# Decoder block: recurrent and attention mixers, cross-attention, routed experts, MLP

A Trainium2 kernel in Tile, and a series of changes to it. Each change is traced through the code, then its result is given.

The kernel keeps the residual `hT` and the high and low parts `XH` and `XL` of the projection input in SBUF and runs the projections as three matmuls per block over split fp32r operands. `Stream` loads weight chunks in a fixed order through four `raw` buffers and splits each into `hi` and `lo` tiles, three of each, which `take` hands to the matmuls. `Chains` steps generators such as `norm_chain` and `setup` between projection units, and `evac` holds results back while the chain named by `gate` is live. Matmul outputs go to one-bank PSUM tiles of tag `mm` or `at`, from `psA`, then `psD`, then `psB`, each used after the previous one is closed. The scheduler records each tile's reads and writes and makes the semaphore waits from them, and a slot is handed on when its tile's last access is done.

## The inputs

The reference program's inputs, by name, type and shape:

~~~text
x: float32 [1, 256, 1024]
mem: float32 [1, 256, 1024]
g_mix: float32 [1, 1024]
w_in: float32 [1, 1024, 2312]
conv_w: float32 [1, 4, 512]
conv_b: float32 [1, 512]
b_igate: float32 [1, 4]
b_fgate: float32 [1, 4]
g_mhead: float32 [1, 512]
sinks: float32 [1, 8]
w_out: float32 [1, 1024, 1024]
g_cross: float32 [1, 1024]
g_mem: float32 [1, 1024]
w_xq: float32 [1, 1024, 1024]
w_xk: float32 [1, 1024, 1024]
w_xv: float32 [1, 1024, 1024]
w_xo: float32 [1, 1024, 1024]
g_ffn: float32 [1, 1024]
w_pq: float32 [1, 1024, 2048]
sub_keys1: float32 [1, 128, 128]
sub_keys2: float32 [1, 128, 128]
expert_down: float32 [1, 16384, 1024]
expert_up: float32 [1, 16384, 1024]
g_final: float32 [1024]
p_2: float32 [1, 1, 256, 256]
norm_mix_2: float32 [1, 1024]
w_in_2: float32 [1, 1024, 8208]
gla_gate_w2_2: float32 [1, 16, 512]
gla_gate_b_2: float32 [1, 512]
gla_out_norm_2: float32 [1, 4, 256]
moba_q_norm_2: float32 [1, 128]
moba_k_norm_2: float32 [1, 128]
w_branch_a_2: float32 [1, 1024, 1024]
w_branch_b_2: float32 [1, 1024, 1024]
w_out_2: float32 [1, 1024, 1024]
norm_mlp_2: float32 [1, 1024]
w_up_2: float32 [1, 1024, 4096]
w_down_2: float32 [1, 4096, 1024]
norm_ple_2: float32 [1, 1024]
w_ple_gate_2: float32 [1, 1024, 1024]
w_ple_2: float32 [1, 256, 1024]
~~~

## The kernel

This version passes the check below. Parts that the changes do not touch are left out, as marked.

~~~python
from contextlib import ExitStack
import numpy as np
import concourse.bass as bass
import concourse.tile as tile
from concourse import mybir
from concourse._compat import with_exitstack
import concourse._compat as _compat
def _quiet(msg, *args, **kwargs):
    pass
_compat.warn_once_per_call_stack = _quiet
_compat.log.warn_once_per_call_stack = _quiet
FT = mybir.dt.float32
FR = mybir.dt.float32r
I32 = mybir.dt.int32
BF = mybir.dt.bfloat16
U32 = mybir.dt.uint32
AF = mybir.ActivationFunctionType
OP = mybir.AluOpType
AX = mybir.AxisListType
PSUM = bass.MemoryType.PSUM
EPS = 1e-6
NEG = -1.0e30
COLS = {}
_n = 0
for _name, _w in (("g_mix", 8), ("g_mem", 8), ("g_cross", 8), ("g_ffn", 8), ("g_final", 8), ("norm_mix", 8),
                  ("norm_mlp", 8), ("norm_ple", 8), ("conv_w", 16), ("conv_b", 4), ("gate_b", 4)):
    COLS[_name] = (_n, _n + _w)
    _n += _w
NCOL = _n
ROWS = {}
# ... lines 31 to 34 left out
NROW = _n
CHUNKS = {}
# ... lines 37 to 43 left out
NCHUNK = _n
class Stream:
    def __init__(self, nc, raw, split, order, depth, ahead):
        self.nc, self.raw, self.split = nc, raw, split
        self.order, self.depth, self.ahead = order, depth, ahead
        self.loaded = self.cut = self.taken = 0
        self.raws, self.parts = {}, {}
        self.pattern = ()
    def load(self, upto):
        while self.loaded < min(upto, len(self.order)):
            t = self.raw.tile([128, 1024], FT, tag="raw", name="raw")
            self.nc.sync.dma_start(t, self.order[self.loaded][1])
            self.raws[self.loaded] = t
            self.loaded += 1
    def cut_upto(self, upto):
        while self.cut < min(upto, len(self.order)):
            self.load(self.cut + self.depth)
            c = self.cut
            raw = self.raws.pop(c)
            hi = self.split.tile([128, 1024], FR, tag="hi", name="hi")
            lo = self.split.tile([128, 1024], FR, tag="lo", name="lo")
            first, second = self.pattern[c % len(self.pattern)]
            if first == "V":
                self.nc.vector.tensor_copy(hi, raw)
            else:
                self.nc.scalar.copy(hi, raw)
            (self.nc.vector if second == "V" else self.nc.gpsimd).tensor_tensor(lo, raw, hi, op=OP.subtract)
            self.parts[c] = (hi, lo)
            self.cut += 1
    def take(self, name, kept=0):
        assert self.order[self.taken][0] == name, (self.order[self.taken][0], name)
        self.cut_upto(self.taken + self.ahead - kept)
        c = self.taken
        self.taken += 1
        return self.parts.pop(c)
class Chains:
    def __init__(self):
        self.out, self.live = set(), {}
        self.gate, self.held = None, []
    def start(self, name, gen):
        self.live[name] = [gen, 0]
    def _step(self, name):
        ch = self.live[name]
        try:
            ch[1] = next(ch[0])
        except StopIteration:
            del self.live[name]
            self.out.add(name)
    def evac(self, name, fns):
        self.held.append((name, fns))
        self.flush()
        self.tick()
    def flush(self):
        while self.held and self.gate not in self.live:
            name, fns = self.held.pop(0)
            for fn in fns:
                fn()
            self.out.add(name)
    def tick(self):
        for name in list(self.live):
            ch = self.live[name]
            if isinstance(ch[1], str):
                if ch[1] not in self.out:
                    continue
                ch[1] = 0
            elif ch[1] > 1:
                ch[1] -= 1
                continue
            self._step(name)
        self.flush()
    def finish(self, name):
        while name in self.live:
            w = self.live[name][1]
            assert not isinstance(w, str) or w in self.out, (name, w)
            self._step(name)
        self.flush()
@with_exitstack
def block_kernel(ctx, tc, xT, memT, pT, wst, dwn, upw, keysT, gate_w2, cols, rows, out, dbg=None):
    nc = tc.nc
    V, A, G, T = nc.vector, nc.scalar, nc.gpsimd, nc.tensor
    ctx.enter_context(tc.manual_schedule())
    const = ctx.enter_context(tc.tile_pool(name="const", bufs=1))
    rawp = ctx.enter_context(tc.tile_pool(name="rawp", bufs=4))
    splitp = ctx.enter_context(tc.tile_pool(name="splitp", bufs=3))
    resid = ctx.enter_context(tc.tile_pool(name="resid", bufs=1))
# ... lines 129 to 131 left out
    for s in seq:
        if s == "DOWN":
            order += [(f"down{j}", dwn[j]) for j in range(128)]
        elif s == "UP":
            order += [(f"upw{j}", upw[:, j]) for j in range(128)]
        else:
            a, b = CHUNKS[s]
            order += [(f"{s}{i}", wst[a + i]) for i in range(b - a)]
    ws = Stream(nc, rawp, splitp, order, 4, 3)
    ws.pattern = ("AV", "AG")
    ch = Chains()
    ch.gate = "norm"
    hT = resid.tile([128, 8, 256], FT)
    XH = resid.tile([128, 8, 256], FR)
    XL = resid.tile([128, 8, 256], FR)
    colt = const.tile([128, NCOL], FT)
    nc.scalar.dma_start(colt, cols)
    xv_ = xT.rearrange("(k p) t -> p k t", p=128)
    for i in range(4):
        nc.sync.dma_start(hT[:, 2 * i:2 * i + 2], xv_[:, 2 * i:2 * i + 2])
        if i == 1:
            ws.load(1)
    ws.load(4)
    jp = const.tile([128, 128], FT)
    G.iota(jp, pattern=[[1, 128]], base=0, channel_multiplier=-1, allow_small_or_imprecise_dtypes=True)
    iota = const.tile([128, 128], FT)
    G.iota(iota, pattern=[[1, 128]], base=0, channel_multiplier=0, allow_small_or_imprecise_dtypes=True)
    ident = const.tile([128, 128], FT)
    V.tensor_scalar(ident, jp, 0.0, None, op0=OP.is_equal)
    ones = const.tile([128, 128], FT)
    V.memset(ones, 1.0)
    gfm = const.tile([128, 8], FT)
    gf2 = const.tile([128, 8], FT)
    rn = const.tile([128, 4], FT)
    nwm = const.tile([128, 16], FT)
    nwi = const.tile([128, 16], I32)
    nww = const.tile([128, 16], FT)
    acc = resid.tile([128, 256], FT)
    Rb = resid.tile([128, 256], FT)
    def col(name, i=0):
        a, _ = COLS[name]
        return colt[:, a + i:a + i + 1]
    V.tensor_tensor(gfm, colt[:, COLS["g_final"][0]:COLS["g_final"][1]],
                    colt[:, COLS["norm_mix"][0]:COLS["norm_mix"][1]], op=OP.mult)
    gfin = colt[:, COLS["g_final"][0]:COLS["g_final"][1]]
    V.tensor_tensor(gf2, gfin, gfin, op=OP.mult)
    def bank(pool, tag, **kw):
        return pool.tile([128, 512], FT, tag=tag, name=tag, bufs={'mm': 4, 'at': 4}[tag], **kw)
    def flat2(ap):
        return ap if len(ap.shape) == 2 else ap.rearrange("p a b -> p (a b)")
    def rsqrt(y, a, scale):
        m = nwm[:, 0:a.shape[1]]
        V.tensor_scalar(m, a, scale, EPS, op0=OP.mult, op1=OP.add)
        newton(y, m)
    def newton(y, m):
        n = m.shape[1]
        i, w = nwi[:, 0:n], nww[:, 0:n]
        V.tensor_scalar(i, m.bitcast(I32), 1, None, op0=OP.logical_shift_right)
        V.tensor_scalar(y.bitcast(I32), i, -1.0, float(0x5F3759DF), op0=OP.mult, op1=OP.add)
        for _ in range(3):
            V.tensor_tensor(w, y, y, op=OP.mult)
            V.scalar_tensor_tensor(w, m, -0.5, w, op0=OP.mult, op1=OP.mult)
            V.scalar_tensor_tensor(y, w, 1.5, y, op0=OP.add, op1=OP.mult)
    def parts(n, src, g, hi, lo):
        A.activation(hi[:, n], src[:, n], AF.Copy, scale=g)
        V.scalar_tensor_tensor(lo[:, n], src[:, n], g, hi[:, n], op0=OP.mult, op1=OP.subtract)
    def squares(n, src, sq, total=None, eng=None, **kw):
        total = acc if total is None else total
        if n == 0:
            A.activation(total, src[:, n], AF.Square, **kw)
        else:
            q = sq.tile([128, 256], FT, tag="sq", name="sq", bufs=2)
            A.activation(q, src[:, n], AF.Square, **kw)
            (eng or G).tensor_tensor(total, total, q, op=OP.add)
    def prep(n, src, g, hi, lo, sq, total=None, eng=None):
        parts(n, src, g, hi, lo)
        squares(n, src, sq, total, eng)
    def spread(pool, tag, nat, dst, tmp):
        ps = bank(pool, tag)[:, 0:256]
        for tb in range(2):
            T.matmul(ps[:, tb * 128:tb * 128 + 128], lhsT=ones, rhs=tmp[:, tb], start=True, stop=True)
        A.copy(dst, ps)
    def norm_chain(pool, tag, work, nat, dst, total=None, wait=0, gap=1):
        if wait:
            yield wait
        total = acc if total is None else total
        ps = bank(pool, tag)
        for tb in range(2):
            T.matmul(ps[:, tb:tb + 1], lhsT=total[:, tb * 128:tb * 128 + 128], rhs=ones[:, 0:1], start=True, stop=True)
        rsqrt(nat, ps[:, 0:2], 1.0 / 1024)
        dg = work.tile([128, 2, 128], FT, tag="dg", name="dg")
        for tb in range(2):
            V.tensor_scalar(dg[:, tb], ident, nat[:, tb:tb + 1], None, op0=OP.mult)
        yield gap
        spread(pool, tag, nat, dst, dg)
    def mm3(ps, wh, wl, xh, xl, start, stop):
        T.matmul(ps, lhsT=wh, rhs=xh, start=start, stop=False)
        T.matmul(ps, lhsT=wh, rhs=xl, start=False, stop=False)
        T.matmul(ps, lhsT=wl, rhs=xh, start=False, stop=stop)
    def unit_T(pool, name, xs, evac, ks=range(8), needs=()):
        for c in needs:
            ch.finish(c)
        wh, wl = ws.take(name)
        ps = bank(pool, "mm")[:, :256]
        for i, kd in enumerate(ks):
            mm3(ps, wh[:, kd * 128:kd * 128 + 128], wl[:, kd * 128:kd * 128 + 128], xs[0][:, kd], xs[1][:, kd],
                i == 0, i == 7)
        ch.evac(name, [lambda: evac(ps)])
    def unit_N(pool, names, xs, evac, n=512, needs=()):
        for c in needs:
            ch.finish(c)
        pss = [bank(pool, "mm")[:, :n] for _ in range(2)]
        per = 1024 // n
        for c, name in enumerate(names):
            wh, wl = ws.take(name)
            for k in range(per):
                kd = c * per + k
# ... lines 249 to 257 left out
    def cut(hi, lo, src):
        A.copy(hi, src)
        V.tensor_tensor(lo, src, hi, op=OP.subtract)
    def times(dst):
        return lambda ps: V.tensor_tensor(dst, ps, Rb, op=OP.mult)
    def add_and_prep(n, gname, work):
        def evac(ps):
            V.tensor_tensor(hT[:, n], ps, hT[:, n], op=OP.add)
            prep(n, hT, col(gname, n), XH, XL, work)
        return evac
    xs = (XH, XL)
    with ExitStack() as es:
        wk = es.enter_context(tc.tile_pool(name="wk", bufs=1))
        psA = es.enter_context(tc.tile_pool(name="psA", bufs=4, space=PSUM))
        rowt = wk.tile([128, 528], FT)
        nc.scalar.dma_start(rowt, bass.AP(tensor=rows.tensor, offset=rows.offset, ap=[[0, 128], [1, 528]]))
        memt = wk.tile([128, 8, 256], FT, tag="t8", name="memt")
        for n in range(8):
            prep(n, hT, col("g_mix", n), XH, XL, wk, eng=V)
            if n == 3:
                ws.cut_upto(1)
        ws.cut_upto(2)
        tri = wk.tile([128, 128], FT)
        V.tensor_scalar(tri, jp, 0.0, None, op0=OP.is_ge)
        maskA = wk.tile([128, 384], FT)
        V.tensor_scalar(maskA[:, 0:128], jp, 0.0, NEG, op0=OP.is_gt, op1=OP.mult)
        V.tensor_scalar(maskA[:, 128:256], jp, 0.0, NEG, op0=OP.is_le, op1=OP.mult)
        V.tensor_copy(maskA[:, 256:384], maskA[:, 0:128])
        sel = wk.tile([4, 4, 128], FT)
        V.tensor_copy(sel, ident[0:4, 0:4, None].to_broadcast([4, 4, 128]))
        rx = rn[:, 0:2]
        ch.start("norm", norm_chain(psA, "at", wk, rx, Rb, wait=1))
        memh = wk.tile([128, 8, 256], FR)
        meml = wk.tile([128, 8, 256], FR)
        accm = wk.tile([128, 256], FT)
        Rm = wk.tile([128, 256], FT)
        rm = wk.tile([128, 2], FT)
        def mem_chain():
            yield "aq0"
            nc.sync.dma_start(memt, memT.rearrange("(k p) t -> p k t", p=128))
            yield "mq1"
            for n in range(8):
                prep(n, memt, col("g_mem", n), memh, meml, wk, total=accm)
                yield 1
            yield 1
            yield from norm_chain(psA, "at", wk, rm, Rm, total=accm, gap=2)
        ch.start("mem", mem_chain())
        av = wk.tile([128, 2, 128], FT)
        gz = wk.tile([128, 2, 8], FT)
        em = wk.tile([128, 2, 4], FT)
        rs = wk.tile([128, 2, 4], FT)
        E = wk.tile([128, 4, 384], FT)
        cin = wk.tile([128, 4, 259], FT)
        V.memset(cin[:, :, 0:3], 0.0)
        cv = wk.tile([128, 4, 256], FT)
        v1 = wk.tile([128, 2, 4, 130], FT)
        G.memset(v1[:, :, :, 128:130], 1.0)
        gs = wk.tile([128, 2, 512], FT)
        mixh = wk.tile([128, 8, 256], FR, tag="mixh", name="mixh")
        mixl = wk.tile([128, 8, 256], FR, tag="mixl", name="mixl")
        def mlstm():
            yield "avg1"
            zf = gz[:, :, 4:8]
            lf = wk.tile([128, 2, 4], FT)
            tg = wk.tile([128, 2, 4], FT)
            bs = wk.tile([128, 2, 4], FT)
            V.scalar_tensor_tensor(tg, zf, -1.0, zf, op0=OP.mult, op1=OP.min)
            A.activation(tg, tg, AF.Exp)
            A.activation(tg, tg, AF.Ln, bias=1.0)
            V.scalar_tensor_tensor(lf, zf, 0.0, tg, op0=OP.min, op1=OP.subtract)
            yield 2
            bps = bank(psA, "at")
            T.matmul(bps[:, 0:4], lhsT=tri, rhs=lf[:, 0], start=True, stop=True)
            T.matmul(bps[:, 4:8], lhsT=ones, rhs=lf[:, 0], start=True, stop=False)
            T.matmul(bps[:, 4:8], lhsT=tri, rhs=lf[:, 1], start=False, stop=True)
            V.tensor_copy(bs, bps[:, 0:8].rearrange("p (a b) -> p a b", a=2))
            V.tensor_tensor(rs, gz[:, :, 0:4], bs, op=OP.subtract)
            yield 1
            rps = bank(psA, "at")
            for tb in range(2):
                T.transpose(rps[0:4, tb * 128:tb * 128 + 128], rs[:, tb], ident)
            rT = wk.tile([4, 256], FT)
            V.tensor_copy(rT, rps[0:4, 0:256])
            mT = wk.tile([4, 256], FT)
# ... lines 342 to 346 left out
            V.tensor_tensor(em, mps[:, 0:8].rearrange("p (a b) -> p a b", a=2), bs, op=OP.add)
            A.activation(em, em, AF.Exp, scale=-1.0)
            for hp in range(2):
                mb = bank(psA, "at")
# ... lines 351 to 353 left out
                for i in range(2):
                    h = 2 * hp + i
                    V.tensor_scalar(E[:, h, 0:256], mb[:, i * 256:i * 256 + 256], rs[:, 0, h:h + 1], 0.0,
                                    op0=OP.subtract, op1=OP.max)
                    V.tensor_scalar(E[:, h, 256:384], mb[:, i * 256 + 128:i * 256 + 256], rs[:, 1, h:h + 1], 0.0,
                                    op0=OP.subtract, op1=OP.max)
                yield 1
            A.activation(E, E, AF.Exp, scale=-1.0)
            for c0 in (0, 256):
                G.affine_select(E[:, :, c0:c0 + 128], E[:, :, c0:c0 + 128], pattern=[[0, 4], [1, 128]],
# ... lines 364 to 370 left out
            W = wk.tile([128, 4, 384], FT)
# ... lines 372 to 381 left out
            hm = wk.tile([128, 2, 512], FT)
            den = wk.tile([128, 8], FT)
            ssq = wk.tile([128, 8], FT)
            rh = wk.tile([128, 8], FT)
            num = wk.tile([128, 2, 4, 129], FT)
            for tb in range(2):
                for hp in range(2):
# ... lines 389 to 399 left out
                    for i in range(2):
                        h = 2 * hp + i
                        scr = wk.tile([128, 128], FT, tag="scr", name="scr")
                        A.activation(scr, num[:, tb, h, 0:128], AF.Square,
                                     accum_out=ssq[:, tb * 4 + h:tb * 4 + h + 1])
                yield 1
# ... lines 406 to 432 left out
        akT = wk.tile([128, 256], FT)
        aqT = wk.tile([128, 4, 256], FT)
        spans = ((0, 128), (128, 384))
        def window():
            sA = wk.tile([128, 8, 384], FT, tag="t12", name="sA")
            mxA = wk.tile([128, 8, 2], FT)
            esk = wk.tile([128, 8, 2], FT)
            smA = wk.tile([128, 8, 2], FT)
# ... lines 441 to 467 left out
            for b in range(5):
# ... lines 469 to 482 left out
                if b < 4:
                    for h in (b, b + 4):
# ... lines 485 to 487 left out
                        pas[h] = wk.tile([128, 384], FT, tag="pA", name="pA", bufs=2)
                        A.copy(pas[h], tp)
                    yield 1
        def ev_avg(tb, ps):
            A.activation(av[:, tb], ps[:, 0:128], AF.Copy, scale=rx[:, tb:tb + 1])
            V.scalar_tensor_tensor(gz[:, tb], ps[:, 128:136], rx[:, tb:tb + 1], rowt[:, 0:8], op0=OP.mult, op1=OP.add)
        def ev_conv(ps, b):
            V.tensor_tensor(cin[:, b, 3:259], ps, Rb, op=OP.mult)
            c0 = COLS["conv_w"][0] + 4 * b
            V.tensor_scalar(cv[:, b], cin[:, b, 0:256], colt[:, c0:c0 + 1], col("conv_b", b), op0=OP.mult, op1=OP.add)
            for j in range(1, 4):
                V.scalar_tensor_tensor(cv[:, b], cin[:, b, j:j + 256], colt[:, c0 + j:c0 + j + 1], cv[:, b],
                                       op0=OP.mult, op1=OP.add)
        def ev_mo(tb, ps):
            A.activation(gs[:, tb], ps, AF.Sigmoid, scale=rx[:, tb:tb + 1])
            G.tensor_tensor(gs[:, tb], gs[:, tb], rowt[:, 16:528], op=OP.mult)
# ... lines 504 to 519 left out
        kxT = wk.tile([128, 8, 256], FT)
        vx = wk.tile([128, 2, 1024], FT)
# ... lines 522 to 529 left out
        qx = wk.tile([128, 8, 256], FT, tag="t8", name="qx")
        oh = wk.tile([128, 8, 256], FR, tag="mixh", name="oh")
        ol = wk.tile([128, 8, 256], FR, tag="mixl", name="ol")
        P = wk.tile([128, 4, 2, 256], FT, tag="t12", name="P")
        PT = wk.tile([128, 4, 2, 256], FT)
        def cross():
            mx = wk.tile([128, 4, 2], FT)
            sm = wk.tile([128, 4, 2], FT)
# ... lines 538 to 585 left out
    with ExitStack() as es:
        big = es.enter_context(tc.tile_pool(name="big", bufs=1))
        eD = es.enter_context(ExitStack())
        psD = eD.enter_context(tc.tile_pool(name="psD", bufs=4, space=PSUM))
        cb = big.tile([128, 128, 256], FT)
        e1T = big.tile([128, 256], FT)
        e2T = big.tile([128, 256], FT)
        gT = big.tile([128, 256], FT)
# ... lines 594 to 596 left out
        def carve(shape, dt=FT):
            nonlocal base
            n = int(np.prod(shape[1:]))
            ap = flat[:, base:base + n]
            base += n
            if dt is not FT:
                ap = ap.bitcast(dt)
            if len(shape) == 3:
                ap = ap.rearrange("p (a b) -> p a b", a=shape[1])
            elif len(shape) == 4:
                ap = ap.rearrange("p (a b c) -> p a b c", a=shape[1], b=shape[2])
            return ap
        kt = carve([128, 2, 128])
        nc.sync.dma_start(kt, keysT.rearrange("p (a n) -> p a n", a=2))
# ... lines 611 to 626 left out
        class _Dg:
            @staticmethod
            def tile(*a, **k):
                return dgt
        ch.start("norm", norm_chain(psD, "at", _Dg, rn[:, 0:2], Rb))
        for n in range(16):
            unit_T(psD, f"pq{n}", xs, times(qh[:, n]))
        def scores(tb, q4):
            ps = bank(psD, "at")
            for i in range(4):
                hh = q4 * 4 + i
                T.matmul(ps[:, i * 128:i * 128 + 128], lhsT=qh[:, hh, tb * 128:tb * 128 + 128], rhs=kt[:, hh % 2],
                         start=True, stop=True)
            return ps
        held = {}
        for n in range(10):
            if n < 8:
                V.scalar_tensor_tensor(xn[:, n], hT[:, n], col("g_ffn", n), Rb, op0=OP.mult, op1=OP.mult)
                A.copy(XH[:, n], xn[:, n])
                held[n] = scores(n // 4, n % 4)
            if 0 < n < 9:
                V.tensor_tensor(XL[:, n - 1], xn[:, n - 1], XH[:, n - 1], op=OP.subtract)
            if n > 1:
                A.copy(sc[:, (n - 2) // 4, (n - 2) % 4 * 4:(n - 2) % 4 * 4 + 4],
# ... lines 651 to 653 left out
        def top16(vals, idx, src, scratch):
            V.max(vals[:, 0:8], src)
            V.max_index(idx[:, 0:8], vals[:, 0:8], src)
            V.match_replace(scratch, vals[:, 0:8], src, -3.0e38)
            V.max(vals[:, 8:16], scratch)
            V.max_index(idx[:, 8:16], vals[:, 8:16], scratch)
        def routing():
# ... lines 661 to 663 left out
            for tb in range(2):
# ... lines 665 to 669 left out
                for h in range(8):
# ... lines 671 to 673 left out
                    yield 1
                V.tensor_tensor(e3, ts, ts[:, :, 0:1].to_broadcast([128, 8, 16]), op=OP.subtract)
                A.activation(ee, ee, AF.Exp)
                V.tensor_reduce(sm8, e3, axis=AX.X, op=OP.add)
# ... lines 678 to 701 left out
        def hots(t):
            o = big.tile([128, 2, 128], FT, tag="ring", name="ring", bufs=8)
            V.tensor_scalar(o[:, 0], iota, e1T[:, t:t + 1], None, op0=OP.is_equal)
            V.tensor_scalar(o[:, 1], iota, e2T[:, t:t + 1], gT[:, t:t + 1], op0=OP.is_equal, op1=OP.mult)
            return o
        def gating():
            yield "routing"
# ... lines 709 to 728 left out
        def ev_down(ps, j):
            t = front["t"]
            if t < 256:
                A.activation(cb[:, j, t:256], ps[:, t:256], AF.Gelu)
            if t > 0:
                A.activation(ps[:, 0:t], ps[:, 0:t], AF.Gelu)
                V.tensor_tensor(cb[:, j, 0:t], ps[:, 0:t], cb[:, j, 0:t], op=OP.mult)
            front["j"] = j + 1
        ch.start("routing", routing())
        ch.start("gating", gating())
        ws.pattern = ("AG", "AG", "AG", "AV")
        for j in range(128):
            if "routing" in ch.out:
                ws.pattern = ("AG",)
            unit_T(psD, f"down{j}", xs, lambda ps, j=j: ev_down(ps, j), needs=("routing",) if j == J0 else ())
        ch.finish("gating")
        ws.pattern = ("AV", "AG")
        coefs = {}
        def coef(j):
            hi, lo = (big.tile([128, 256], FR, tag="ring", name="ring", bufs=8) for _ in range(2))
            A.copy(hi, cb[:, j])
            V.tensor_tensor(lo, cb[:, j], hi, op=OP.subtract)
            coefs[j] = hi, lo
        eD.close()
        psB = ctx.enter_context(tc.tile_pool(name="psB", bufs=4, space=PSUM))
        sums = [bank(psB, "at") for i in range(3)] + [bank(psB, "mm")]
        coef(0)
        coef(1)
        def up(j, w, n):
            o = sums[n // 2][:, (n % 2) * 256:(n % 2) * 256 + 256]
            wh, wl = (x[:, n * 128:n * 128 + 128] for x in w)
            ch, cl = coefs[j]
            T.matmul(o, lhsT=wh, rhs=ch, start=j == 0 and n % 2 == 0, stop=False)
            T.matmul(o, lhsT=wh, rhs=cl, start=False, stop=False)
            T.matmul(o, lhsT=wl, rhs=ch, start=False, stop=j == 127 and n % 2 == 1)
        for j in range(126):
            coef(j + 2)
            w = ws.take(f"upw{j}")
            for n in range(8):
                up(j, w, n)
        last = [ws.take("upw126"), ws.take("upw127", 1)]
        sq1, sq2 = (flat[:, o:o + 2048].rearrange("p (k t) -> p k t", k=8) for o in (0, 2048))
        def both(i):
            k2 = slice(2 * i, 2 * i + 2)
            A.activation(sq1[:, k2], hT[:, k2], AF.Square)
            for n in (2 * i, 2 * i + 1):
                A.activation(sq2[:, n], hT[:, n], AF.Square, scale=col("g_final", n))
        def total(i):
            V.tensor_tensor(sq1[:, 0:2], sq1[:, 0:2], sq1[:, 2 * i:2 * i + 2], op=OP.add)
            G.tensor_tensor(sq2[:, 0:2], sq2[:, 0:2], sq2[:, 2 * i:2 * i + 2], op=OP.add)
        ws.pattern = ("AV",)
        for i in range(4):
            for n in (2 * i, 2 * i + 1):
                for j in range(2):
                    up(126 + j, last[j], n)
            k2 = slice(2 * i, 2 * i + 2)
            V.tensor_tensor(hT[:, k2], sums[i].rearrange("p (a t) -> p a t", a=2), hT[:, k2], op=OP.add)
            for n in (2 * i, 2 * i + 1):
                A.activation(XH[:, n], hT[:, n], AF.Copy, scale=gfm[:, n:n + 1])
            for n in (2 * i - 2, 2 * i - 1) if i < 3 else (4, 5, 6, 7):
                if n >= 0:
                    V.scalar_tensor_tensor(XL[:, n], hT[:, n], gfm[:, n:n + 1], XH[:, n], op0=OP.mult,
                                           op1=OP.subtract)
            if i < 2:
                both(i)
        ws.cut_upto(ws.taken + 3)
        for i in range(2, 4):
            both(i)
        for i in range(1, 4):
            total(i)
        V.tensor_tensor(sq1[:, 0], sq1[:, 0], sq1[:, 1], op=OP.add)
        G.tensor_tensor(sq2[:, 0], sq2[:, 0], sq2[:, 1], op=OP.add)
        acc1, acc2 = sq1[:, 0], sq2[:, 0]
        if dbg:
            dbg("h3", hT)
    with ExitStack() as es:
        wk = es.enter_context(tc.tile_pool(name="wk2", bufs=1))
        psA = psB
        R1 = wk.tile([128, 256], FT)
        rowt = wk.tile([128, 1280], FT)
        w2 = wk.tile([16, 512], FT)
        rr = wk.tile([128, 2], FT)
        dg = wk.tile([128, 2, 2, 128], FT, tag="dg", name="dg")
        def norms():
            yield 2
            ps = bank(psA, "at")
            for i, a in enumerate((acc1, acc2)):
                for tb in range(2):
                    T.matmul(ps[:, 2 * i + tb:2 * i + tb + 1], lhsT=a[:, tb * 128:tb * 128 + 128], rhs=ones[:, 0:1],
                             start=True, stop=True)
            m = nwm[:, 0:4]
            V.tensor_scalar(m[:, 0:2], ps[:, 0:2], 1.0 / 1024, EPS, op0=OP.mult, op1=OP.add)
            V.tensor_scalar(m[:, 2:4], m[:, 0:2], EPS, None, op0=OP.mult)
            V.scalar_tensor_tensor(m[:, 2:4], ps[:, 2:4], 1.0 / 1024, m[:, 2:4], op0=OP.mult, op1=OP.add)
            newton(rn, m)
            r1 = rn[:, 0:2]
            V.tensor_copy(rr, rn[:, 2:4])
            for tb in range(2):
                V.tensor_scalar(dg[:, 0, tb], ident, rr[:, tb:tb + 1], None, op0=OP.mult)
            yield 1
            spread(psA, "at", rr, Rb, dg[:, 0])
        def stream():
            yield "norms"
# ... lines 832 to 838 left out
            for n in range(8):
                V.scalar_tensor_tensor(hT[:, n], hT[:, n], col("g_final", n), R1, op0=OP.mult, op1=OP.mult)
                if n % 2:
                    yield 1
# ... lines 843 to 845 left out
        rst = wk.tile([128, 16, 64], FT, tag="t12", name="rst")
        amask = wk.tile([128, 128], U32)
        tq = wk.tile([128, 128], FT)
        kg = wk.tile([128, 128], FT)
        lrT = wk.tile([16, 256], FT)
        gl = wk.tile([128, 4, 4, 256], FT, tag="t16a", name="gl")
        z, B, ex, gkT = gl[:, 0], gl[:, 1], gl[:, 2], gl[:, 3]
        gm = wk.tile([128, 4, 4, 256], FT, tag="t16b", name="gm")
# ... lines 854 to 856 left out
        gv = wk.tile([128, 2, 1024], FT, tag="t8a", name="gv")
        qz = wk.tile([128, 4, 3, 128], FT, tag="t8c", name="qz")
        og = wk.tile([128, 2, 2, 1024], FT, tag="t16d", name="og")
        on, gr = og[:, 0], og[:, 1]
        rA = wk.tile([128, 8], FT)
        ssq = wk.tile([128, 8], FT)
        kn = wk.tile([128, 2, 1024], FT, tag="t8b", name="kn")
        qk = wk.tile([128, 2, 8, 256], FT, tag="t16c", name="qk")
        qT, kT = qk[:, 0], qk[:, 1]
        ssk = wk.tile([128, 16], FT)
        rk = wk.tile([128, 16], FT)
        rq = wk.tile([128, 16], FT)
        def gla():
            yield "lr0"
            yield 1
            for hp in range(2):
                ps = bank(psA, "at")
                for i in range(2):
                    h = 2 * hp + i
                    T.matmul(ps[:, i * 256:i * 256 + 256], lhsT=w2[:, h * 128:h * 128 + 128], rhs=lrT, start=True,
                             stop=True)
                    V.tensor_scalar(z[:, h], ps[:, i * 256:i * 256 + 256], col("gate_b", h), None, op0=OP.add)
            V.scalar_tensor_tensor(ex, z, -1.0, z, op0=OP.mult, op1=OP.min)
            A.activation(ex, ex, AF.Exp)
            A.activation(ex, ex, AF.Ln, bias=1.0)
            yield 1
            V.scalar_tensor_tensor(ex, z, 0.0, ex, op0=OP.min, op1=OP.subtract)
            if dbg:
                dbg("la", ex)
            V.tensor_tensor_scan(B.rearrange("p h t -> p (h t)"), rst.rearrange("p a b -> p (a b)"),
                                 ex.rearrange("p h t -> p (h t)"), 0.0, op0=OP.mult, op1=OP.add)
            yield 1
            A.activation(ex, B, AF.Exp, scale=1.0 / 16)
            A.activation(z, B, AF.Exp, scale=-1.0 / 16)
            yield "gq3"
            dec = wk.tile([128, 4, 4], FT)
# ... lines 893 to 896 left out
            V.tensor_tensor(z.rearrange("p h (c l) -> p (h c) l", l=64), B4[:, :, 63:64].to_broadcast([128, 16, 64]),
                            B4, op=OP.subtract)
            A.activation(z, z, AF.Exp, scale=1.0 / 16)
            yield 1
            V.tensor_tensor(z, gkT, z, op=OP.mult)
# ... lines 902 to 909 left out
            S = wk.tile([128, 4, 3, 256], FT, tag="t12", name="S")
# ... lines 911 to 931 left out
            for h in range(4):
# ... lines 933 to 940 left out
                for tb in range(2):
                    scr = wk.tile([128, 256], FT, tag="scr", name="scr")
                    A.activation(scr, ps[:, tb * 256:tb * 256 + 256], AF.Square,
                                 accum_out=ssq[:, 2 * h + tb:2 * h + tb + 1])
                A.copy(on[:, :, h * 256:h * 256 + 256], ps.rearrange("p (a d) -> p a d", a=2))
# ... lines 946 to 959 left out
                        h = 2 * q + i
                        T.transpose(ps[:, i * 256 + tb * 128:i * 256 + tb * 128 + 128],
                                    kn[:, tb, h * 128:h * 128 + 128], ident)
                A.copy(kT[:, 2 * q:2 * q + 2], ps.rearrange("p (a t) -> p a t", a=2))
        dist = wk.tile([128, 384], FT)
        dmask = wk.tile([128, 384], FT)
        def setup():
            yield "norms"
            ws.pattern = ("AV", "AG")
            yield 1
            nc.scalar.dma_start(w2, gate_w2)
            nc.scalar.dma_start(rowt, bass.AP(tensor=rows.tensor, offset=rows.offset + 528, ap=[[0, 128], [1, 1280]]))
            G.memset(rst, 1.0)
            G.memset(rst[:, :, 0:1], 0.0)
            G.memset(qz, 0.0)
            G.memset(aT, 0.0)
            V.tensor_scalar(tq, jp, 0.0, None, op0=OP.is_ge)
            V.memset(tq[0:64, 64:128], 0.0)
            V.tensor_copy(amask, tq)
            V.tensor_copy(dist[:, 0:128], jp)
            V.tensor_scalar(dist[:, 128:256], jp, -128.0, None, op0=OP.add)
            V.tensor_copy(dist[:, 256:384], jp)
            V.memset(dmask, 0.0)
            for c0 in (0, 256):
                V.tensor_scalar(dmask[:, c0:c0 + 128], jp, 0.0, NEG, op0=OP.is_gt, op1=OP.mult)
        ssp = wk.tile([128, 2, 8], FT)
        def ev_bq(ps, h):
            V.tensor_tensor(qT[:, h], ps, Rb, op=OP.mult)
        def qsquares():
            for h in range(8):
                yield f"bq{h}"
                q = wk.tile([128, 256], FT, tag="qsq", name="qsq", bufs=2)
                A.activation(q, qT[:, h], AF.Square)
                yield 1
                ps = bank(psA, "at")
                for tb in range(2):
                    T.matmul(ps[:, tb:tb + 1], lhsT=q[:, tb * 128:tb * 128 + 128], rhs=ones[:, 0:1], start=True,
                             stop=True)
                V.tensor_copy(ssp[:, :, h], ps[:, 0:2])
            rsqrt(rq, ssp.rearrange("p a b -> p (a b)"), 1.0 / 128)
            V.tensor_scalar(rq, rq, 128.0 ** -0.5, None, op0=OP.mult)
        def moba():
# ... lines 1002 to 1004 left out
            sB = wk.tile([128, 8, 384], FT, tag="t12", name="sB")
            mxB = wk.tile([128, 8, 2], FT)
            smB = wk.tile([128, 8, 2], FT)
            for h in range(8):
# ... lines 1009 to 1011 left out
                bias = wk.tile([128, 384], FT, tag="bias", name="bias", bufs=1)
# ... lines 1013 to 1025 left out
            oB = wk.tile([128, 2, 8, 256], FR, tag="t16a", name="oB")
            state["oB"] = oB
            pbs = {}
            for h in range(9):
# ... lines 1030 to 1039 left out
                if h < 8:
# ... lines 1041 to 1044 left out
                    pbs[h] = wk.tile([128, 384], FT, tag="pB", name="pB", bufs=2)
# ... lines 1046 to 1048 left out
        def gla_out():
            yield "gr7"
            yield "gla"
            oA = wk.tile([128, 2, 8, 256], FR, tag="t16b", name="oA")
# ... lines 1053 to 1067 left out
        def nat(dst, g):
            return lambda tb, ps: A.activation(dst[:, tb, g * 512:g * 512 + 512], ps, AF.Copy, scale=rr[:, tb:tb + 1])
        def ev_bk(tb, ps, g):
            A.activation(kn[:, tb, g * 512:g * 512 + 512], ps, AF.Copy, scale=rr[:, tb:tb + 1])
            for i in range(4):
                h = 4 * g + i
                kk = kn[:, tb, h * 128:h * 128 + 128]
                scr = wk.tile([128, 256], FT, tag="scr2", name="scr2")
                V.scalar_tensor_tensor(scr[:, 0:128], kk, 1.0, kk, op0=OP.mult, op1=OP.mult,
                                       accum_out=ssk[:, tb * 8 + h:tb * 8 + h + 1])
        def ev_gr(tb, ps, g):
            r = gr[:, tb, g * 512:g * 512 + 512]
            A.activation(r, ps, AF.Silu, scale=rr[:, tb:tb + 1])
            G.tensor_tensor(r, r, rowt[:, g * 512:g * 512 + 512], op=OP.mult)
        for c, gen in (("setup", setup()), ("gla", gla()), ("keys", keys()), ("squares", qsquares()), ("moba", moba()),
                       ("gla_out", gla_out())):
            ch.start(c, gen)
        unit_T(psA, "lr0", xs, lambda ps: V.tensor_tensor(lrT, ps[0:16], Rb[0:16], op=OP.mult))
        for n in range(4):
            unit_T(psA, f"gk{n}", xs, times(gkT[:, n]))
# ... lines 1088 to 1096 left out
        bv = wk.tile([128, 2, 1024], FT, tag="t8c", name="bv")
# ... lines 1098 to 1102 left out
        sga = wk.tile([128, 8, 256], FT, tag="t8a", name="sga")
        sgb = wk.tile([128, 8, 256], FT, tag="t8b", name="sgb")
        def ev_gate(ps, dst):
            V.tensor_tensor(dst, ps, Rb, op=OP.mult)
            A.activation(dst, dst, AF.Sigmoid)
        for n in range(8):
# ... lines 1109 to 1118 left out
        def ev_wb(ps, n):
            V.tensor_tensor(sgb[:, n], ps, sgb[:, n], op=OP.mult)
            V.tensor_tensor(sgb[:, n], sgb[:, n], sga[:, n], op=OP.add)
            A.copy(XH[:, n], sgb[:, n])
            G.tensor_tensor(XL[:, n], sgb[:, n], XH[:, n], op=OP.subtract)
# ... lines 1124 to 1127 left out
        YH, YL = XH, XL
        MH = wk.tile([128, 8, 256], FR, tag="t8a", name="MH")
        ML = wk.tile([128, 8, 256], FR, tag="t8b", name="ML")
        def ev_wo2(ps, n):
            V.tensor_tensor(hT[:, n], ps, hT[:, n], op=OP.add)
            prep(n, hT, col("norm_mlp", n), MH, ML, wk)
# ... lines 1134 to 1137 left out
        u = [wk.tile([128, 2, 8, 256], FR, tag=t, name="u") for t in ("t16a", "t16b", "t16c", "t16d")]
        def ev_up(ps, n):
            r = wk.tile([128, 256], FT, tag="r", name="r", bufs=3)
            s_ = wk.tile([128, 256], FT, tag="s", name="s", bufs=2)
            hi, lo = u[n // 8][:, 0, n % 8], u[n // 8][:, 1, n % 8]
            V.scalar_tensor_tensor(r, ps, 0.0, Rb, op0=OP.max, op1=OP.mult)
            A.activation(hi, r, AF.Square)
            V.tensor_tensor(s_, r, r, op=OP.mult)
            G.tensor_tensor(lo, s_, hi, op=OP.subtract)
# ... lines 1147 to 1160 left out
        pt = wk.tile([128, 2, 256], FT, tag="pt", name="pt")
        nc.sync.dma_start(pt, pT.rearrange("(k p) t -> p k t", p=128))
        ph = wk.tile([128, 2, 256], FR)
        pl = wk.tile([128, 2, 256], FR)
        cut(ph, pl, pt)
        pw = wk.tile([128, 8, 256], FT, tag="t8a", name="pw")
# ... lines 1167 to 1177 left out
        def ev_pg(ps, n):
            r = wk.tile([128, 256], FT, tag="r", name="r", bufs=3)
            V.tensor_tensor(r, ps, Rb, op=OP.mult)
            A.activation(r, r, AF.Sigmoid)
            V.tensor_tensor(r, r, pw[:, n], op=OP.mult)
            V.tensor_tensor(hT[:, n], hT[:, n], r, op=OP.add)
            nc.sync.dma_start(outv[:, n], hT[:, n])
        for n in range(8):
            unit_T(psA, f"pg{n}", xs, lambda ps, n=n: ev_pg(ps, n))
def _pack(i):
    w_in, w_in2 = i["w_in"][0], i["w_in_2"][0]
    chunks = np.empty((NCHUNK, 128, 1024), np.float32)
    def put(name, a):
        lo, hi = CHUNKS[name]
        chunks[lo:hi] = a.reshape(hi - lo, 128, 1024)
    def t(w):
        k, n = w.shape
        return w.reshape(k // 1024, 8, 128, n // 128, 128).transpose(3, 0, 2, 1, 4)
    def n(w, width=512):
        per = 1024 // width
        return w.reshape(8 // per, per, 128, w.shape[1] // width, width).transpose(3, 0, 2, 1, 4)
# ... lines 1199 to 1230 left out
    cols = np.empty((128, NCOL), np.float32)
    def col(name, a):
        lo, hi = COLS[name]
        cols[:, lo:hi] = a
# ... lines 1235 to 1244 left out
    def c(a):
        return np.ascontiguousarray(a)
# ... lines 1247 to 1258 left out
def kernel(**inputs):
# ... lines 1260 to 1263 left out
    for name, a in _pack({k: np.asarray(v) for k, v in inputs.items()}).items():
        arrays[f"in_{name}"] = a
        args.append(nc.dram_tensor(f"in_{name}", a.shape, mybir.dt.from_np(a.dtype), kind="ExternalInput").ap())
    args.append(nc.dram_tensor("out_0", (1024, 256), FT, kind="ExternalOutput").ap())
# ... lines 1268 to 1272 left out
~~~

## The check

Each version is built for the chip and then run in the instruction-level simulator with its race detector on. The run must end, and the outputs must be finite and agree with the reference within bounds. A version can fail by a data race (a PSUM bank conflict among them), a semaphore race, a deadlock, NaN or inf, wrong values, a read of memory that it has not written, or a refusal by the build. The simulator fills memory that was never written with NaN and refuses most reads of bytes that still belong to an earlier tile. Tile gives a tile its slot at its first write; tiles of one tag take their slots in the order in which the code first writes them, while other ready work may be reordered; a deadlock over slots is found when the kernel is built.

## Change 1, to the kernel above

~~~diff
--- before.py
+++ after.py
@@ -751,7 +751,7 @@
             coefs[j] = hi, lo
         eD.close()
         psB = ctx.enter_context(tc.tile_pool(name="psB", bufs=4, space=PSUM))
-        sums = [bank(psB, "at") for i in range(3)] + [bank(psB, "mm")]
+        sums = [bank(psB, "at") for i in range(4)]
         coef(0)
         coef(1)
         def up(j, w, n):
@@ -796,9 +796,7 @@
             both(i)
         for i in range(1, 4):
             total(i)
-        V.tensor_tensor(sq1[:, 0], sq1[:, 0], sq1[:, 1], op=OP.add)
-        G.tensor_tensor(sq2[:, 0], sq2[:, 0], sq2[:, 1], op=OP.add)
-        acc1, acc2 = sq1[:, 0], sq2[:, 0]
+        acc1, acc2 = sq1[:, 0:2], sq2[:, 0:2]
         if dbg:
             dbg("h3", hT)
     with ExitStack() as es:
@@ -814,8 +812,9 @@
             ps = bank(psA, "at")
             for i, a in enumerate((acc1, acc2)):
                 for tb in range(2):
-                    T.matmul(ps[:, 2 * i + tb:2 * i + tb + 1], lhsT=a[:, tb * 128:tb * 128 + 128], rhs=ones[:, 0:1],
-                             start=True, stop=True)
+                    for k in range(2):
+                        T.matmul(ps[:, 2 * i + tb:2 * i + tb + 1], lhsT=a[:, k, tb * 128:tb * 128 + 128],
+                                 rhs=ones[:, 0:1], start=k == 0, stop=k == 1)
             m = nwm[:, 0:4]
             V.tensor_scalar(m[:, 0:2], ps[:, 0:2], 1.0 / 1024, EPS, op0=OP.mult, op1=OP.add)
             V.tensor_scalar(m[:, 2:4], m[:, 0:2], EPS, None, op0=OP.mult)
@@ -966,7 +965,6 @@
         def setup():
             yield "norms"
             ws.pattern = ("AV", "AG")
-            yield 1
             nc.scalar.dma_start(w2, gate_w2)
             nc.scalar.dma_start(rowt, bass.AP(tensor=rows.tensor, offset=rows.offset + 528, ap=[[0, 128], [1, 1280]]))
             G.memset(rst, 1.0)
~~~

The change takes all four `sums` banks from tag `at`, moves the last addition of the square sums into accumulating matmuls in `norms`, and drops a `yield 1` from `setup`. Two things are to be checked: whether `at` has a slot for each `sums` bank and later for `norms`, and whether each two-matmul group over `acc1` or `acc2` sums its column without disturbing the others in `ps`.

Tag `at` has four slots in `psB`. At `j == 0` the matmuls with `n` of 0, 2, 4 and 6 first write the four `sums` banks, one slot each, and the loop allocates no other PSUM tile. The bank in `norms` is first written by a matmul that reads `acc1`. That value comes from squares of all eight blocks of `hT`, so the four additions have read every `sums` bank and its slot is free.

After `total(1)` to `total(3)`, `sq1[:, 0]` holds the even blocks' sum and `sq1[:, 1]` the odd ones'; `sq2` likewise. Each column of `ps` gets `k == 0` with `start` and then `k == 1`. By the Trainium skill, "PSUM — Partial Sum Buffer", a starting matmul clears written-bits over the whole bank but leaves data. The two matmuls of a column are adjacent, and matmuls complete in program order. The second finds its bit set and adds, and a later start finds every earlier column finished, so the bits it clears there are no longer needed. Both halves are summed into columns 0 to 3.

Verdict: it passes the check.

Result: the version passed the check.

## Change 2, on top of change 1

~~~diff
--- before.py
+++ after.py
@@ -171,12 +171,8 @@
     def col(name, i=0):
         a, _ = COLS[name]
         return colt[:, a + i:a + i + 1]
-    V.tensor_tensor(gfm, colt[:, COLS["g_final"][0]:COLS["g_final"][1]],
-                    colt[:, COLS["norm_mix"][0]:COLS["norm_mix"][1]], op=OP.mult)
-    gfin = colt[:, COLS["g_final"][0]:COLS["g_final"][1]]
-    V.tensor_tensor(gf2, gfin, gfin, op=OP.mult)
     def bank(pool, tag, **kw):
-        return pool.tile([128, 512], FT, tag=tag, name=tag, bufs={'mm': 4, 'at': 4}[tag], **kw)
+        return pool.tile([128, 512], FT, tag=tag, name=tag, bufs={"mm": 5, "at": 3}[tag], **kw)
     def flat2(ap):
         return ap if len(ap.shape) == 2 else ap.rearrange("p a b -> p (a b)")
     def rsqrt(y, a, scale):
@@ -271,12 +267,28 @@
         psA = es.enter_context(tc.tile_pool(name="psA", bufs=4, space=PSUM))
         rowt = wk.tile([128, 528], FT)
         nc.scalar.dma_start(rowt, bass.AP(tensor=rows.tensor, offset=rows.offset, ap=[[0, 128], [1, 528]]))
+        warm = bank(psA, "at")
+        for i in range(22):
+            T.matmul(warm[:, 0:128], lhsT=ones, rhs=ones, start=True, stop=True)
+        A.activation(gf2, ones[:, 0:8], AF.Copy, scale=ones[:, 0:1])
         memt = wk.tile([128, 8, 256], FT, tag="t8", name="memt")
-        for n in range(8):
-            prep(n, hT, col("g_mix", n), XH, XL, wk, eng=V)
-            if n == 3:
-                ws.cut_upto(1)
-        ws.cut_upto(2)
+        for i in range(4):
+            for n in (2 * i, 2 * i + 1):
+                A.activation(XH[:, n], hT[:, n], AF.Copy, scale=col("g_mix", n))
+            if i < 3:
+                ws.cut_upto(i + 1)
+            for n in (2 * i, 2 * i + 1):
+                V.scalar_tensor_tensor(XL[:, n], hT[:, n], col("g_mix", n), XH[:, n], op0=OP.mult, op1=OP.subtract)
+        for i in range(4):
+            k2 = slice(2 * i, 2 * i + 2)
+            A.activation(memt[:, k2], hT[:, k2], AF.Square)
+            if i > 0:
+                G.tensor_tensor(memt[:, 0:2], memt[:, 0:2], memt[:, k2], op=OP.add)
+        G.tensor_tensor(acc, memt[:, 0], memt[:, 1], op=OP.add)
+        V.tensor_tensor(gfm, colt[:, COLS["g_final"][0]:COLS["g_final"][1]],
+                        colt[:, COLS["norm_mix"][0]:COLS["norm_mix"][1]], op=OP.mult)
+        gfin = colt[:, COLS["g_final"][0]:COLS["g_final"][1]]
+        V.tensor_tensor(gf2, gfin, gfin, op=OP.mult)
         tri = wk.tile([128, 128], FT)
         V.tensor_scalar(tri, jp, 0.0, None, op0=OP.is_ge)
         maskA = wk.tile([128, 384], FT)
@@ -286,7 +298,7 @@
         sel = wk.tile([4, 4, 128], FT)
         V.tensor_copy(sel, ident[0:4, 0:4, None].to_broadcast([4, 4, 128]))
         rx = rn[:, 0:2]
-        ch.start("norm", norm_chain(psA, "at", wk, rx, Rb, wait=1))
+        ch.start("norm", norm_chain(psA, "at", wk, rx, Rb, wait=2))
         memh = wk.tile([128, 8, 256], FR)
         meml = wk.tile([128, 8, 256], FR)
         accm = wk.tile([128, 256], FT)
~~~

The change splits the banks five `mm` to three `at`, adds 22 matmuls into `warm`, and rebuilds the opening split and square sum, with `memt` as scratch. Two things are to be checked: whether all `sums` banks can hold `at` slots at once through the `up` loop, and whether `acc` holds the sum of all eight squared blocks of `hT` before `norm_chain` reads it.

`bank` gives `at` three slots, while the version it starts from takes all four `sums` with `bank(psB, "at")`. At `j == 0`, `n` of 0, 2 and 4 first write `sums[0]` to `sums[2]` and hold the three slots. `n` of 6 first writes `sums[3]` and needs a fourth. A slot returns only when an addition into `hT` reads its bank, after the matmuls of chunks `upw126` and `upw127`.

Those chunks must be split first. After `take` of `upw0`, the three `hi` slots belong to `upw0`, `upw1` and `upw2`. Each is read by `up` with `n` of 6 and 7, which write `sums[3]`, so none is released. The next `take` needs a fourth `hi` for `upw3` and waits on them. The additions wait on later chunks, and `sums[3]` waits on the additions: the circle is closed.

The squares fill all eight blocks of `memt`, GpSimd adds pairs 1 to 3 into `memt[:, 0:2]`, and `acc` joins the two before `norm_chain` reads it. That place holds, but the build stops at `sums`.

Verdict: it deadlocks.

Result: the version deadlocked.

~~~text
DeadlockException: Deadlock detected!
Tile hi_8938 (needed by I-8940, InstTensorCopy from kernel.py::69) is waiting for a slot of tag 'hi' (without tag= or offset=, a tile's tag is its name) of pool 'splitp' (bufs=3); all of that tag's slots are held by hi_8818, hi_8851, hi_8904.
Tile at_8889 (needed by I-8926, InstMatmult from kernel.py::773) is waiting for a slot of tag 'at' (without tag= or offset=, a tile's tag is its name) of pool 'psB' (bufs=3); all of that tag's slots are held by at_8886, at_8887, at_8888.
Tile raw_8970 (needed by I-8971, InstDMACopy from kernel.py::55) is waiting for a slot of tag 'raw' (without tag= or offset=, a tile's tag is its name) of pool 'rawp' (bufs=4); all of that tag's slots are held by raw_8816, raw_8849, raw_8902, raw_8936.
[cut]
~~~

## Change 3, on top of change 1

~~~diff
--- before.py
+++ after.py
@@ -171,12 +171,8 @@
     def col(name, i=0):
         a, _ = COLS[name]
         return colt[:, a + i:a + i + 1]
-    V.tensor_tensor(gfm, colt[:, COLS["g_final"][0]:COLS["g_final"][1]],
-                    colt[:, COLS["norm_mix"][0]:COLS["norm_mix"][1]], op=OP.mult)
-    gfin = colt[:, COLS["g_final"][0]:COLS["g_final"][1]]
-    V.tensor_tensor(gf2, gfin, gfin, op=OP.mult)
     def bank(pool, tag, **kw):
-        return pool.tile([128, 512], FT, tag=tag, name=tag, bufs={'mm': 4, 'at': 4}[tag], **kw)
+        return pool.tile([128, 512], FT, tag=tag, name=tag, bufs={"mm": 5, "at": 3}[tag], **kw)
     def flat2(ap):
         return ap if len(ap.shape) == 2 else ap.rearrange("p a b -> p (a b)")
     def rsqrt(y, a, scale):
@@ -271,12 +267,28 @@
         psA = es.enter_context(tc.tile_pool(name="psA", bufs=4, space=PSUM))
         rowt = wk.tile([128, 528], FT)
         nc.scalar.dma_start(rowt, bass.AP(tensor=rows.tensor, offset=rows.offset, ap=[[0, 128], [1, 528]]))
+        warm = bank(psA, "at")
+        for i in range(4):
+            T.matmul(warm[:, 0:128], lhsT=ones, rhs=ones, start=True, stop=True)
+        A.activation(gf2, ones[:, 0:8], AF.Copy, scale=ones[:, 0:1])
         memt = wk.tile([128, 8, 256], FT, tag="t8", name="memt")
-        for n in range(8):
-            prep(n, hT, col("g_mix", n), XH, XL, wk, eng=V)
-            if n == 3:
-                ws.cut_upto(1)
-        ws.cut_upto(2)
+        for i in range(4):
+            for n in (2 * i, 2 * i + 1):
+                A.activation(XH[:, n], hT[:, n], AF.Copy, scale=col("g_mix", n))
+            if i < 3:
+                ws.cut_upto(i + 1)
+            for n in (2 * i, 2 * i + 1):
+                V.scalar_tensor_tensor(XL[:, n], hT[:, n], col("g_mix", n), XH[:, n], op0=OP.mult, op1=OP.subtract)
+        for i in range(4):
+            k2 = slice(2 * i, 2 * i + 2)
+            A.activation(memt[:, k2], hT[:, k2], AF.Square)
+            if i > 0:
+                G.tensor_tensor(memt[:, 0:2], memt[:, 0:2], memt[:, k2], op=OP.add)
+        G.tensor_tensor(acc, memt[:, 0], memt[:, 1], op=OP.add)
+        V.tensor_tensor(gfm, colt[:, COLS["g_final"][0]:COLS["g_final"][1]],
+                        colt[:, COLS["norm_mix"][0]:COLS["norm_mix"][1]], op=OP.mult)
+        gfin = colt[:, COLS["g_final"][0]:COLS["g_final"][1]]
+        V.tensor_tensor(gf2, gfin, gfin, op=OP.mult)
         tri = wk.tile([128, 128], FT)
         V.tensor_scalar(tri, jp, 0.0, None, op0=OP.is_ge)
         maskA = wk.tile([128, 384], FT)
@@ -286,7 +298,7 @@
         sel = wk.tile([4, 4, 128], FT)
         V.tensor_copy(sel, ident[0:4, 0:4, None].to_broadcast([4, 4, 128]))
         rx = rn[:, 0:2]
-        ch.start("norm", norm_chain(psA, "at", wk, rx, Rb, wait=1))
+        ch.start("norm", norm_chain(psA, "at", wk, rx, Rb, wait=2))
         memh = wk.tile([128, 8, 256], FR)
         meml = wk.tile([128, 8, 256], FR)
         accm = wk.tile([128, 256], FT)
~~~

The change splits the banks five `mm` to three `at`, adds four matmuls into `warm`, and regroups the opening work on `XH`, `XL` and `acc`, with `memt` holding the squares. Two things are to be checked: whether `memt` is fully consumed as scratch before `mem_chain` loads `memT` into it, and whether the `at` tag can hold every `sums` bank until it is added into `hT`.

The scalar engine writes squares into `memt[:, k2]`, and GpSimd adds three pairs into `memt[:, 0:2]`. The last use as scratch is `G.tensor_tensor(acc, memt[:, 0], memt[:, 1], op=OP.add)`. `mem_chain` is started after that line and issues `nc.sync.dma_start(memt, memT.rearrange("(k p) t -> p k t", p=128))` only after `yield "aq0"`. It is the same tile, so the recorded read makes the load wait. This place holds.

All four `sums` carry tag `at`, which now has three slots. At `j == 0` the banks for `n` of 0, 2 and 4 fill them, and `up(0, w, 6)` must first write the fourth. The three are freed by the additions into `hT`, which need chunk `upw127`.

`splitp` holds three `hi` tiles: `upw0`, `upw1` and `upw2`. All three have pending reads by matmuls into `sums[3]`, so none is freed, and splitting `upw3` waits for a slot. Without it no later chunk reaches the matmuls, no addition runs, and no `at` slot returns: a deadlock.

Verdict: it deadlocks.

Result: the version deadlocked.

~~~text
DeadlockException: Deadlock detected!
Tile hi_8920 (needed by I-8922, InstTensorCopy from kernel.py::69) is waiting for a slot of tag 'hi' (without tag= or offset=, a tile's tag is its name) of pool 'splitp' (bufs=3); all of that tag's slots are held by hi_8800, hi_8833, hi_8886.
Tile at_8871 (needed by I-8908, InstMatmult from kernel.py::773) is waiting for a slot of tag 'at' (without tag= or offset=, a tile's tag is its name) of pool 'psB' (bufs=3); all of that tag's slots are held by at_8868, at_8869, at_8870.
Tile raw_8952 (needed by I-8953, InstDMACopy from kernel.py::55) is waiting for a slot of tag 'raw' (without tag= or offset=, a tile's tag is its name) of pool 'rawp' (bufs=4); all of that tag's slots are held by raw_8798, raw_8831, raw_8884, raw_8918.
[cut]
~~~

## Change 4, on top of change 1

~~~diff
--- before.py
+++ after.py
@@ -141,6 +141,8 @@
     ws.pattern = ("AV", "AG")
     ch = Chains()
     ch.gate = "norm"
+    ones = const.tile([128, 128], FT)
+    V.memset(ones, 1.0)
     hT = resid.tile([128, 8, 256], FT)
     XH = resid.tile([128, 8, 256], FR)
     XL = resid.tile([128, 8, 256], FR)
@@ -149,17 +151,13 @@
     xv_ = xT.rearrange("(k p) t -> p k t", p=128)
     for i in range(4):
         nc.sync.dma_start(hT[:, 2 * i:2 * i + 2], xv_[:, 2 * i:2 * i + 2])
-        if i == 1:
-            ws.load(1)
-    ws.load(4)
+        ws.load(i + 1)
     jp = const.tile([128, 128], FT)
     G.iota(jp, pattern=[[1, 128]], base=0, channel_multiplier=-1, allow_small_or_imprecise_dtypes=True)
     iota = const.tile([128, 128], FT)
     G.iota(iota, pattern=[[1, 128]], base=0, channel_multiplier=0, allow_small_or_imprecise_dtypes=True)
     ident = const.tile([128, 128], FT)
     V.tensor_scalar(ident, jp, 0.0, None, op0=OP.is_equal)
-    ones = const.tile([128, 128], FT)
-    V.memset(ones, 1.0)
     gfm = const.tile([128, 8], FT)
     gf2 = const.tile([128, 8], FT)
     rn = const.tile([128, 4], FT)
@@ -176,7 +174,7 @@
     gfin = colt[:, COLS["g_final"][0]:COLS["g_final"][1]]
     V.tensor_tensor(gf2, gfin, gfin, op=OP.mult)
     def bank(pool, tag, **kw):
-        return pool.tile([128, 512], FT, tag=tag, name=tag, bufs={'mm': 4, 'at': 4}[tag], **kw)
+        return pool.tile([128, 512], FT, tag=tag, name=tag, **kw)
     def flat2(ap):
         return ap if len(ap.shape) == 2 else ap.rearrange("p a b -> p (a b)")
     def rsqrt(y, a, scale):
~~~

The change creates and fills `ones` earlier, issues one `ws.load` after each `hT` load, and drops the explicit `bufs` argument in `bank`. Two things are to be checked: whether the count that tag `at` inherits from `psB` covers all four `sums` banks, and whether the interleaved `ws.load` calls keep the chunk order and the number of `raw` tiles that `cut_upto` relies on.

Without the `bufs` argument, `bank` takes the count of its pool, and `psB` is opened with `bufs=4`. The four `sums` banks of tag `at` are first written at `j == 0` by `n` of 0, 2, 4 and 6 and fill four slots exactly. The `up` loop allocates no further PSUM tile. The later bank in `norms` is written from `acc1`, which depends on all four additions into `hT`, so the slots have been given back.

`load` runs while `self.loaded` is below its argument, so calls with 1, 2, 3 and 4 load chunks 0 to 3 of `order`, one each, into the four `raw` slots. `cut_upto(1)` calls `self.load(0 + 4)`, finds four loaded and pops chunk 0. The second split loads chunk 4, whose `raw` slot is free once the copy to `hi` and the subtraction into `lo` have read chunk 0.

`ones` is now filled ahead of all its readers, such as the matmuls in `norm_chain` and `spread`.

Verdict: it passes the check.

Result: the version passed the check.

## Change 5, to the kernel above

~~~diff
--- before.py
+++ after.py
@@ -176,7 +176,7 @@
     gfin = colt[:, COLS["g_final"][0]:COLS["g_final"][1]]
     V.tensor_tensor(gf2, gfin, gfin, op=OP.mult)
     def bank(pool, tag, **kw):
-        return pool.tile([128, 512], FT, tag=tag, name=tag, bufs={'mm': 4, 'at': 4}[tag], **kw)
+        return pool.tile([128, 512], FT, tag=tag, name=tag, bufs={'mm': 6, 'at': 2}[tag], **kw)
     def flat2(ap):
         return ap if len(ap.shape) == 2 else ap.rearrange("p a b -> p (a b)")
     def rsqrt(y, a, scale):
~~~

The change gives the `mm` tag of `bank` six PSUM buffers and the `at` tag two, where each had four. Two things are to be checked: whether the `scores` banks kept in `held` can be written before the copies to `sc` that free earlier ones, and whether the three `at` banks of `sums` can be live together from their first matmul in `up` to their addition into `hT`.

In the `scores` loop, `held[2]` needs an `at` slot while banks 0 and 1 hold both. The copy to `sc` that frees bank 0 is scalar-engine work of the same iteration. It waits for the matmuls of bank 0 and for `A.copy(XH[:, n], xn[:, n])`, and neither needs bank 2. The copy runs, the slot passes on, and this place clears.

`sums` takes three banks of tag `at`. At `j == 0`, `n` of 0 and 2 take the two slots and `up(0, w, 4)` must first write `sums[2]`. `sums[0]` and `sums[1]` are freed only by the additions into `hT`, which follow chunks `upw126` and `upw127`.

The three `hi` slots hold `upw0`, `upw1` and `upw2` after the first `take` in that loop. Each is still to be read by matmuls into `sums[2]`, so none is released, and the split of `upw3` waits for a fourth. No later chunk arrives, the additions never run, and `sums[2]` gets no slot: a deadlock.

Verdict: it deadlocks.

Result: the version deadlocked.

~~~text
DeadlockException: Deadlock detected!
Tile at_8878 (needed by I-8910, InstMatmult from kernel.py::761) is waiting for a slot of tag 'at' (without tag= or offset=, a tile's tag is its name) of pool 'psB' (bufs=2); all of that tag's slots are held by at_8876, at_8877.
Tile hi_8928 (needed by I-8930, InstTensorCopy from kernel.py::69) is waiting for a slot of tag 'hi' (without tag= or offset=, a tile's tag is its name) of pool 'splitp' (bufs=3); all of that tag's slots are held by hi_8808, hi_8841, hi_8894.
Tile raw_8960 (needed by I-8961, InstDMACopy from kernel.py::55) is waiting for a slot of tag 'raw' (without tag= or offset=, a tile's tag is its name) of pool 'rawp' (bufs=4); all of that tag's slots are held by raw_8806, raw_8839, raw_8892, raw_8926.
[cut]
~~~
